# A change to a kernel

A Trainium2 kernel in raw Bass. Each change is traced through the code before it is run; then its result is given, and at the end why.

## The inputs

From the reference program:

~~~python
D_MODEL = 1024
BATCH = 1
SEQ = 512
DEPTH = 1
GRID_W = 64
MEM_LEN = 256
HEAD_DIM = 64
NA_HEADS = 8
NA_WIDTH = NA_HEADS * HEAD_DIM
CONV_WIDTH = D_MODEL - NA_WIDTH
MIX_WIDTH = NA_WIDTH + CONV_WIDTH
CONV_K = 3
NA_WIN_ROWS = 8
NA_WIN_COLS = 16
MEM_HEADS = 4
MEM_HEAD_DIM = 128
MEM_WIDTH = MEM_HEADS * MEM_HEAD_DIM
N_EXPERTS = 16
EC_CAPACITY_FACTOR = 2
EXPERT_FF = 2048
LN_EPS = 1e-5
DN_ALPHA = (2 * DEPTH) ** 0.25
DN_BETA = (8 * DEPTH) ** -0.25
kernel_name = "hybrid_na2d_shortconv_memxattn_ecmoe"
_drawn_inputs = setup_inputs
def setup_inputs(seed: int = 0) -> dict:
    key = jax.random.key(seed)
    ks = jax.random.split(key, 20)
    nrm = lambda k, shape, scale: jax.random.normal(k, shape, jnp.float32) * scale
    L = DEPTH
    return {
        "x": nrm(ks[0], (BATCH, SEQ, D_MODEL), 1.0),
        "mem": nrm(ks[1], (BATCH, MEM_LEN, D_MODEL), 1.0),
        "w_in": nrm(ks[2], (L, D_MODEL, 3 * NA_WIDTH + 3 * CONV_WIDTH), D_MODEL ** -0.5),
        "na_rpb": nrm(ks[3], (L, NA_HEADS, 2 * NA_WIN_ROWS - 1, 2 * NA_WIN_COLS - 1), 0.1),
        "conv_w": nrm(ks[4], (L, CONV_K, CONV_WIDTH), CONV_K ** -0.5),
        "w_mix_out": nrm(ks[5], (L, MIX_WIDTH, D_MODEL), MIX_WIDTH ** -0.5 * DN_BETA),
        "ln1_g": 1.0 + nrm(ks[6], (L, D_MODEL), 0.02),
        "ln1_b": nrm(ks[7], (L, D_MODEL), 0.02),
        "w_mem_q": nrm(ks[8], (L, D_MODEL, MEM_WIDTH), D_MODEL ** -0.5),
        "w_mem_k": nrm(ks[9], (L, D_MODEL, MEM_WIDTH), D_MODEL ** -0.5),
        "w_mem_v": nrm(ks[10], (L, D_MODEL, MEM_WIDTH), D_MODEL ** -0.5),
        "w_mem_out": nrm(ks[11], (L, MEM_WIDTH, D_MODEL), MEM_WIDTH ** -0.5 * DN_BETA),
        "ln2_g": 1.0 + nrm(ks[12], (L, D_MODEL), 0.02),
        "ln2_b": nrm(ks[13], (L, D_MODEL), 0.02),
        "w_router": nrm(ks[14], (L, D_MODEL, N_EXPERTS), D_MODEL ** -0.5),
        "w_exp_gate": nrm(ks[15], (L, N_EXPERTS, D_MODEL, EXPERT_FF), D_MODEL ** -0.5),
        "w_exp_up": nrm(ks[16], (L, N_EXPERTS, D_MODEL, EXPERT_FF), D_MODEL ** -0.5),
        "w_exp_down": nrm(ks[17], (L, N_EXPERTS, EXPERT_FF, D_MODEL), EXPERT_FF ** -0.5 * DN_BETA),
        "ln3_g": 1.0 + nrm(ks[18], (L, D_MODEL), 0.02),
        "ln3_b": nrm(ks[19], (L, D_MODEL), 0.02),
    }
def setup_inputs(seed=0):
    import zlib
    import numpy as np
    out = dict(_drawn_inputs(seed))
    spreads = {}
    factors = {'na_rpb': 8.0,
     'ln1_b': 2.804,
     'ln3_g': 24.741,
     'ln3_b': 24.153,
     'ln2_g': 2.678,
     'ln2_b': 3.719}
    for name, (base, spread) in spreads.items():
        noise = np.random.default_rng([zlib.crc32(name.encode()), seed]).standard_normal(out[name].shape)
        drawn = base * np.exp(spread * noise) if base else spread * noise
        out[name] = __import__('jax').numpy.asarray(drawn.astype(out[name].dtype))
    for name, factor in factors.items():
        out[name] = (out[name] * factor).astype(out[name].dtype)
    return out
~~~

## The kernel

This version passes the check below. Parts that the changes do not touch are left out, as marked.

~~~python
from contextlib import ExitStack
import concourse.bass as bass
import numpy as np
from concourse import mybir
F32 = mybir.dt.float32
F32R = mybir.dt.float32r
ALU = mybir.AluOpType
ACT = mybir.ActivationFunctionType
AX = mybir.AxisListType.X
P = 128
D, S, M = 1024, 512, 256
KT, TT, MT = D // P, S // P, M // P
GRID_W, ROWS = 64, S // 64
# ... lines 14 to 16 left out
MH = 4
E, CAP, FF = 16, 64, 2048
PAIRS = E // 2
ALPHA = float(2 ** 0.25)
EPS = 1e-5
FMIN = float(np.finfo(np.float32).min)
SLOT = 4096
SLOTS = 8
FIRST = 3
EXTRA = 8
EXTRAS = 2
CPE = 12
# ... lines 29 to 32 left out
C_ID, C_TRI, C_ONE, C_RANK, C_MASK = 0, 128, 256, 384, 448
C_N = C_MASK + 3 * 2 * 16
def shape_constants():
# ... lines 36 to 43 left out
    for kind, g in enumerate((0, 1, 3)):
# ... lines 45 to 60 left out
PIECES = 24
PIECE_CHUNK = [c for c in (0, 1, 2, 5, 6, 7) for _ in range(4)]
PIECE_PJ = list(range(12)) + list(range(PJ_C, PJ_OUT))
OUT_K = (4, 6, 0, 2)
OUT_ORDER = [(k + 4) % KT for k in range(KT)]
POOL_GROUPS, DVE_GROUPS = (0, 1, 4, 5), (2, 3, 6, 7)
# ... lines 67 to 74 stand in the diff
        def sb(name, *shape):
            return ctx.enter_context(nc.sbuf_tensor(name, [P, *shape], F32))
        def sem(name):
            return ctx.enter_context(nc.semaphore(name))
        ring = sb("ring", SLOTS * SLOT)
        res = sb("res", TT, D)
        xT = sb("xT", KT, S)
        yt = sb("yt", SLOT)
        work = sb("work", 6 * 512)
        kv = sb("kv", 2048)
        ln = sb("ln", 2, D)
# ... lines 86 to 88 left out
        stat = sb("stat", 96)
        def parts(name, tensor, at, *shape):
            return nc.alloc_sbuf_tensor_at(name, [P, *shape], F32R, offset=nc.lookup_mloc(tensor).addr + 4 * at)
# ... lines 92 to 94 left out
        y_hi = parts("y_hi", yt, 0, KT, S)
# ... lines 96 to 98 left out
        o_hi = parts("o_hi", yt, 2048, MH, S)
        o_lo = parts("o_lo", xT, 0, MH, S)
        mo_w = [parts("mo_hi", ring, SLOT, MH, D), parts("mo_lo", ring, 2 * SLOT, MH, D)]
# ... lines 102 to 107 left out
        mem_tok = yt[:, 0:2048].rearrange("p (t d) -> p t d", t=MT)
        rpb_win = ln[:, :, :].rearrange("p a d -> p (a d)").rearrange("p (h n) -> p h n", h=NAH)
        taps_out = yt[:, 2048:4096].rearrange("p (m t) -> p m t", m=4)
        cq = yt[:, 0:2048].rearrange("p (h t) -> p h t", h=MH)
# ... lines 112 to 115 left out
        vm = kv[:, 1024:2048].rearrange("p (a n) -> p a n", a=MT)
        ident = cst[:, C_ID:C_ID + P]
        y_acc = xT[:, :, :].rearrange("p k t -> p (k t)").rearrange("p (t d) -> p t d", t=TT)
        xeT = yt[:, 0:1024].rearrange("p (k n) -> p k n", k=KT)
        hidT = yt[:, 1024:1536].rearrange("p (s n) -> p s n", s=4)
        ye = yt[:, 1536:2560]
# ... lines 122 to 127 stand in the diff
        gate = kv[:, 64:128].rearrange("p (i t e) -> p i t e", i=PAIRS, t=TT)
        aff = kv[:, 128:192].rearrange("p (t e) -> p t e", t=TT)
        mask_tok = kv[:, 192:256].rearrange("p (t e) -> p t e", t=TT)
        afft, chosen, top8 = work[0:E, 0:512], work[0:E, 512:1024], work[0:E, 1024:1032]
        nmax = [stat[:, 2 * b:2 * b + 2] for b in range(2)]
        ssum = [stat[:, 4 + 2 * b:6 + 2 * b] for b in range(2)]
        rsum = [stat[:, 8 + 2 * b:10 + 2 * b] for b in range(2)]
        bn = stat[:, 12:24].rearrange("p (a n) -> p a n", a=2)
        mv = stat[:, 24:26]
        var_eps = stat[:, 26:27]
# ... lines 138 to 153 stand in the diff
        x_in = [sem(f"x_in{t}") for t in range(TT)]
        q_in = [sem(f"q_in{m}") for m in range(4)]
        ident_in, mem_in, cst_in, small_in = (sem(n) for n in ("ident_in", "mem_in", "cst_in", "small_in"))
        half_set = sem("half_set")
        rpb_padded, rpb_in = sem("rpb_padded"), sem("rpb_in")
        ln_in = sem("ln_in")
        pre_in = {s: sem(f"pre_in{s}") for s in sorted(set(PRE_SLOT))}
        x_turned, x_hi_kept, x_lo_kept = (sem(n) for n in ("x_turned", "x_hi_kept", "x_lo_kept"))
        hi_split, lo_split = sem("hi_split"), sem("lo_split")
        out_hi, out_lo_pool, out_lo_dve = sem("out_hi"), sem("out_lo_pool"), sem("out_lo_dve")
        mq_hi_split, mq_lo_split = sem("mq_hi_split"), sem("mq_lo_split")
        mo_hi_split, mo_lo_split, mem_hi = sem("mo_hi_split"), sem("mo_lo_split"), sem("mem_hi")
        att_hi, conv_gated, conv_hi, x1_hi = (sem(n) for n in ("att_hi", "conv_gated", "conv_hi", "x1_hi"))
        exp_in = [sem(f"exp_in{s}") for s in range(SLOTS)]
        extra_in = [sem(f"extra_in{n}") for n in range(EXTRAS)]
        half_in, y_started = sem("half_in"), sem("y_started")
        exp_used = sem("exp_used")
        turned = sem("turned")
        turn_kept = [sem(f"turn_kept{b}") for b in range(2)]
        projected = sem("projected")
        proj_kept = [sem(f"proj_kept{b}") for b in range(2)]
        scored = sem("scored")
        scores_kept = [sem(f"scores_kept{b}") for b in range(2)]
        pv_done = sem("pv_done")
        att_kept = [sem(f"att_kept{b}") for b in range(2)]
        zeroed, maxed, exped, probs_ready = (sem(n) for n in ("zeroed", "maxed", "exped", "probs_ready"))
        var_ready, gained, rstd_ready, normed, scaled, shifted, summed = (
            sem(n) for n in ("var_ready", "gained", "rstd_ready", "normed", "scaled", "shifted", "summed"))
        vec = sem("vec")
        logits_done, lmaxed, lexped, aff_ready, chosen_ready, ranked = (
            sem(n) for n in ("logits_done", "lmaxed", "lexped", "aff_ready", "chosen_ready", "ranked"))
        half_picked, picked, mixed, mix_kept = (sem(n) for n in ("half_picked", "picked", "mixed", "mix_kept"))
# ... lines 186 to 191 stand in the diff
        pre_src = [cols512(win, 0), cols512(win, 1), cols512(win, 2), cols512(w_mem_k[0], 0), cols512(w_mem_v[0], 0),
                   cols512(win, 4), cols512(win, 5), cols512(win, 3), cols512(wmo, 0), cols512(wmo, 1),
                   cols512(w_mem_q[0], 0), w_mem_out[0].rearrange("(k p) n -> p k n", p=P)]
        def pre_chunk(c):
            s = ring[:, PRE_SLOT[c] * SLOT:(PRE_SLOT[c] + 1) * SLOT]
# ... lines 197 to 206 left out
        def exp_slot(j, first):
            return (j + FIRST - (0 if first and j < EXTRA else EXTRAS)) % SLOTS
        def exp_chunk(j, first):
            if first and j == EXTRA:
                return xT[:, :, :].rearrange("p k t -> p (k t)").rearrange("p (k n) -> p k n", k=4)
            s = exp_slot(j, first)
            return ring[:, s * SLOT:(s + 1) * SLOT].rearrange("p (k n) -> p k n", k=4)
        scattered = [(0, slice(0, 1024), work[:, 2048:3072]), (1, slice(0, 1024), ye), (2, slice(0, 1024), kv[:, 1024:2048]),
                     (3, slice(0, 512), yt[:, 2560:3072]), (3, slice(512, 1024), kv[:, 512:1024])]
        def exp_rhs(j, first, k, c):
# ... lines 217 to 228 left out
        def _(sp):
            def load_pre(c):
                sp.dma_start(pre_chunk(c), pre_src[c]).then_inc(pre_in[PRE_SLOT[c]], 16)
            def load_exp(j, pair=0, first=True):
                landed = extra_in[0] if first and j == EXTRA else exp_in[exp_slot(j, first)]
                if j == CPP - 1:
                    for h, semaphore in enumerate((half_in, landed)):
# ... lines 236 to 238 left out
                sp.dma_start(exp_chunk(j, first), exp_src(pair, j)).then_inc(landed, 16)
            sp.dma_start(cst[:, 0:C_TRI], consts[:, 0:C_TRI]).then_inc(ident_in, 16)
            for t in range(TT):
                sp.dma_start(res[:, t, :], x[0, P * t:P * t + P, :]).then_inc(x_in[t], 16)
            for m in range(4):
                sp.dma_start(raw_piece(m), pre_src[0][:, :, P * m:P * m + P]).then_inc(q_in[m], 16)
            load_pre(1)
            load_pre(2)
            sp.wait_ge(lo_split, 4)
            load_pre(CH_MK)
            sp.wait_ge(lo_split, 8)
            load_pre(CH_MV)
            sp.wait_ge(lo_split, 12)
            load_pre(5)
            sp.wait_ge(projected, PJ_MV)
            load_pre(6)
            sp.wait_ge(projected, PJ_C)
            load_pre(7)
            for c, done in ((CH_OUT, 16), (CH_OUT + 1, 20)):
                sp.wait_ge(lo_split, done)
                load_pre(c)
            sp.wait_ge(projected, PJ_OUT)
            load_pre(CH_MQ)
            sp.wait_ge(projected, PJ_MQ)
            load_pre(CH_MO)
            sp.wait_ge(mq_lo_split, MQ_GROUPS)
            load_exp(0)
            load_exp(1)
            sp.wait_ge(mo_lo_split, MO_GROUPS)
            load_exp(2)
            sp.wait_ge(projected, PJ_MO)
            for m in range(3, 6):
                load_exp(m)
            sp.wait_ge(projected, PJ_MO + 8)
            load_exp(6)
            load_exp(7)
            sp.wait_ge(logits_done, 1)
            load_exp(EXTRA)
            for row, cols, room in scattered:
                sp.dma_start(room, exp_src(0, EXTRA + 1)[:, row, cols]).then_inc(extra_in[1], 16)
            for j in range(EXTRA + EXTRAS, CPP):
                first_lot = j < EXTRA + EXTRAS + SLOTS
                sp.wait_ge(exp_used, j - SLOTS + 1 - (EXTRAS if first_lot else 0))
                load_exp(j)
            with sp.Fori(1, PAIRS) as i:
# ... lines 284 to 294 stand in the diff
        def _(pool):
            nc.gpsimd.memset(neg_half, -0.5).then_inc(half_set, 1)
            for p in range(PIECES):
                pool.wait_ge(hi_split, p + 1)
                nc.gpsimd.tensor_tensor(piece[:, p % 2, 1, :, :], raw_piece(p), piece[:, p % 2, 0, :, :].bitcast(F32),
# ... lines 300 to 328 stand in the diff
                    pool.wait_ge(mq_hi_split, g + 1)
                    nc.gpsimd.tensor_tensor(mq_w[1][:, k, :], pre_chunk(CH_MQ)[:, k, :], mq_w[0][:, k, :].bitcast(F32),
                                            ALU.subtract).then_inc(mq_lo_split, 1)
                if n == TT - 1:
                    for h in range(MO_GROUPS):
# ... lines 334 to 339 stand in the diff
                act.dma_start(ln[:, 0, :], g.to_broadcast([P, D])).then_inc(ln_in, 16)
                act.dma_start(ln[:, 1, :], b.to_broadcast([P, D])).then_inc(ln_in, 16)
            def load_small():
                act.dma_start(mem_tok, mem[0].rearrange("(t p) d -> p t d", p=P)).then_inc(mem_in, 16)
                act.dma_start(cst[:, C_TRI:], consts[:, C_TRI:]).then_inc(cst_in, 16)
# ... lines 345 to 353 left out
            def load_bias():
                act.wait_ge(rpb_padded, 48)
                for r in range(ROWS):
                    src = bass.AP(rpb_pad.tensor, RPB_C * r, [[1, 16], [RPB_R * RPB_C, NAH], [1, seg]])
                    act.dma_start(rpb_win[16 * r:16 * r + 16, :, 0:seg], src).then_inc(rpb_in, 16)
            def split(p):
# ... lines 360 to 365 left out
                nc.scalar.activation(piece[:, p % 2, 0, :, :], raw_piece(p), ACT.Copy).then_inc(hi_split, 1)
# ... lines 367 to 370 left out
            def keep_proj(n, dst, width=512):
                act.wait_ge(projected, n + 1)
                nc.scalar.activation(dst, pj[n % 2][:, 0:width], ACT.Copy).then_inc(proj_kept[n % 2], 1)
            for n in range(2 * TT):
                t, a = divmod(n, 2)
                act.wait_ge(x_turned, n + 1)
                nc.scalar.activation(x_hi[:, 4 * a:4 * a + 4, P * t:P * t + P],
                                     px[n % 4][:, :].rearrange("p (a b) -> p a b", a=4), ACT.Copy).then_inc(x_hi_kept, 1)
# ... lines 379 to 381 left out
            for n in range(4):
# ... lines 383 to 386 left out
                for j in range(2):
                    h = slice(64 * j, 64 * j + 64)
                    last = nc.scalar.activation(qz[h, 2 * n + j, :].rearrange("p (g r c) -> p g r c", g=4, r=ROWS),
                                                pj[n % 2][h, :].rearrange("p (r g c) -> p g r c", r=ROWS, g=4),
                                                ACT.Copy, scale=NAD ** -0.5)
                last.then_inc(proj_kept[n % 2], 1)
# ... lines 393 to 398 left out
            for m in range(4):
# ... lines 400 to 406 left out
                nc.scalar.activation(uT[:, m, P:S].rearrange("p (a r x) -> p a r x", a=3, r=ROWS),
                                     src[:, :].rearrange("p (r c) -> p r c", r=ROWS)[:, :, 8:56]
                                     .rearrange("p r (a x) -> p a r x", a=3), ACT.Copy).then_inc(proj_kept[n % 2], 1)
# ... lines 410 to 416 left out
            def split_out(g):
                raw, hi, _ = out_group(g)
                nc.scalar.activation(hi, raw, ACT.Copy).then_inc(out_hi, 1)
            for u in range(NU):
# ... lines 421 to 423 left out
                for j in range(2):
                    nc.scalar.activation(pr[u % 2][:, j, :], sc[u % 2][:, j, :], ACT.Exp, bias=nmax[u % 2][:, j:j + 1],
                                         accum_out=ssum[u % 2][:, j:j + 1]).then_inc(exped, 1)
                if 4 <= u < NU - 2:
                    split(10 + u)
                for n in FILL[u]:
# ... lines 430 to 435 left out
                    elif n >= PJ_B:
                        act.wait_ge(conv_gated, n - PJ_B + 1)
                        nc.scalar.activation(y_hi[:, 4 + n - PJ_B, :], pj[n % 2][:, :], ACT.Copy).then_inc(conv_hi, 1)
# ... lines 439 to 461 left out
            for g in range(MQ_GROUPS):
                k = slice(2 * g, 2 * g + 2)
                nc.scalar.activation(mq_w[0][:, k, :], pre_chunk(CH_MQ)[:, k, :], ACT.Copy).then_inc(mq_hi_split, 1)
            def keep_x1(t):
                for a in range(2):
                    n = TN_X1 + 2 * t + a
                    act.wait_ge(turned, n + 1)
                    nc.scalar.activation(x_hi[:, 4 * a:4 * a + 4, P * t:P * t + P],
                                         pt[n % 2][:, :].rearrange("p (a b) -> p a b", a=4), ACT.Copy).then_inc(x1_hi, 1)
            def mem_exp(v):
# ... lines 472 to 474 left out
                for j in range(2):
                    nc.scalar.activation(pr[b][:, j, :], ps[b][:, M * j:M * j + M], ACT.Exp,
                                         bias=nmax[b][:, j:j + 1], scale=float(P) ** -0.5,
                                         accum_out=ssum[b][:, j:j + 1]).then_inc(exped, 1)
# ... lines 479 to 492 left out
            for h in range(MH):
                keep_proj(PJ_MQ + 4 + h, cq[:, h, 256:512], 256)
                nc.scalar.activation(mo_w[0][:, h, :], pre_chunk(CH_MO)[:, h, :], ACT.Copy).then_inc(mo_hi_split, 1)
            act.wait_ge(normed, TT)
# ... lines 497 to 505 left out
            keep_mem(MU - 1)
            for n in range(2 * TT - 1):
                t, a = divmod(n, 2)
                keep_turn(TN_X2 + n, xT[:, 4 * a:4 * a + 4, P * t:P * t + P])
            act.wait_ge(normed, 2 * TT)
# ... lines 511 to 517 stand in the diff
                        nc.scalar.activation(silu[g], bank[2 * g][:, :], ACT.Silu).then_inc(silu_done, 1)
                    for g in range(2):
                        act.wait_ge(hid_turned, i * 4 + (2 * e + g + 1))
# ... lines 521 to 543 stand in the diff
                if n >= 2:
                    pe.wait_ge(turn_kept[n % 2], n // 2)
                for a, (src, rows, cols) in enumerate(blocks):
                    mm = nc.tensor.transpose(pt[n % 2][0:cols, a * P:a * P + rows], src, ident[0:rows, 0:rows])
                mm.then_inc(turned, 1)
            def project(n, k, lhs, rhs, width=512):
                if n >= 2:
                    pe.wait_ge(proj_kept[n % 2], n // 2)
                for c in range(k):
                    mm = nc.tensor.matmul(pj[n % 2][:, 0:width], lhs(c), rhs(c), start=c == 0, stop=c == k - 1)
                mm.then_inc(projected, 1)
            def from_x(p):
# ... lines 556 to 565 left out
                for k in range(KT):
                    mm = nc.tensor.matmul(pj[n % 2][:, :], lo[:, k, :], x_hi[:, k, :], start=False, stop=k == KT - 1)
                mm.then_inc(projected, 1)
# ... lines 569 to 572 left out
            for t in range(TT):
                pe.wait_ge(x_in[t], 16)
                for a in range(2):
# ... lines 576 to 578 left out
                    for k in range(4):
                        mm = nc.tensor.transpose(px[n % 4][:, P * k:P * k + P],
                                                 res[:, t, P * (4 * a + k):P * (4 * a + k) + P], ident)
                    mm.then_inc(x_turned, 1)
# ... lines 583 to 608 left out
            def na_scores(u):
# ... lines 610 to 615 left out
                for j in range(2):
                    q = qz[:, 2 * hp + j, P * g:P * g + P]
                    for a in range(2):
                        mm = nc.tensor.matmul(ps[u % 2][:, M * j + P * a:M * j + P * a + P], q,
                                              key_tokens(kT[:, hp, :], (g + a) % 4), start=True, stop=True)
                mm.then_inc(scored, 1)
            def na_pv(u):
# ... lines 623 to 629 left out
                for j in range(2):
                    for a in range(2):
                        v = vp[:, (g + a) % 4, NAD * (2 * hp + j):NAD * (2 * hp + j) + NAD]
                        mm = nc.tensor.matmul(pv[hp % 2][64 * j:64 * j + 64, P * g:P * g + P], v,
# ... lines 634 to 646 left out
            def mix_out(t):
                for c in range(2):
                    n = PJ_OUT + 2 * t + c
                    pe.wait_ge(proj_kept[n % 2], n // 2)
                    for i, k in enumerate(OUT_ORDER):
# ... lines 652 to 665 left out
                        mm = nc.tensor.matmul(acc, yl, w[:, 0, k % 4, :], start=False, stop=i == KT - 1)
# ... lines 667 to 671 left out
            def mem_q(half):
                turns_kept(TN_X1 + 4 * half + 3)
                for h in range(MH):
                    n = PJ_MQ + 4 * half + h
                    pe.wait_ge(proj_kept[n % 2], n // 2)
                    for k in range(KT):
# ... lines 678 to 682 left out
                        mm = nc.tensor.matmul(acc, wl, xh, start=False, stop=k == KT - 1)
# ... lines 684 to 697 left out
            def mem_scores(v):
# ... lines 699 to 706 left out
                for j in range(2):
                    h = 2 * hp + j
                    mm = nc.tensor.matmul(ps[v % 2][:, M * j:M * j + M], cq[:, h, P * t:P * t + P], kmT[:, h, :],
                                          start=True, stop=True)
                mm.then_inc(scored, 1)
            def mem_pv(v):
# ... lines 713 to 716 left out
                for j in range(2):
                    for a in range(2):
                        mm = nc.tensor.matmul(pv[v % 2][:, P * j:P * j + P], vm[:, a, P * (2 * hp + j):P * (2 * hp + j) + P],
                                              prT[v % 2][:, 2 * j + a, :], start=a == 0, stop=a == 1)
                mm.then_inc(pv_done, 1)
            def mem_out(t):
# ... lines 723 to 726 left out
                for c in range(2):
                    n = PJ_MO + 2 * t + c
                    pe.wait_ge(proj_kept[n % 2], n // 2)
                    for h in range(MH):
# ... lines 731 to 735 left out
                        mm = nc.tensor.matmul(acc, ol, wh, start=False, stop=h == MH - 1)
                    mm.then_inc(projected, 1)
# ... lines 738 to 755 left out
            for t in range(TT):
# ... lines 757 to 759 left out
                for k in range(KT):
                    mm = nc.tensor.matmul(ps[0][:, E * t:E * t + E], xT[:, k, P * t:P * t + P], wr[:, k, :],
                                          start=k == 0, stop=k == KT - 1)
            mm.then_inc(logits_done, 1)
# ... lines 764 to 769 left out
            for back in range(TT):
                lhs = cst[:, C_ONE:C_ONE + P] if back else cst[:, C_TRI:C_TRI + P]
                mm = nc.tensor.matmul(ps[1][:, E * back:TT * E], lhs, flat_mask[:, 0:(TT - back) * E],
                                      start=back == 0, stop=back == TT - 1)
            mm.then_inc(ranked, 1)
            def gather(k0, k1):
                for k in range(k0, k1):
                    for t in range(TT):
                        mm = nc.tensor.matmul(pv[k // 4][:, P * (k % 4):P * (k % 4) + P], res[:, t, P * k:P * k + P],
                                              pick[:, t].rearrange("p e n -> p (e n)"), start=t == 0, stop=t == TT - 1)
                if k1 % 4 == 0:
                    mm.then_inc(mixed, 1)
            def expert_in(i, j, first):
                if first and EXTRA <= j < EXTRA + EXTRAS:
                    pe.wait_ge(extra_in[j - EXTRA], 16 * (1 if j == EXTRA else len(scattered)))
                elif first and j < EXTRA:
# ... lines 786 to 798 stand in the diff
                                                     ident)
                        mm.then_inc(mixed, 1)
                    for g in range(2):
                        if not first or e:
                            pe.wait_ge(hid_ready, i * 4 + (2 * e + g - 1))
                        for n in range(4):
                            j = CPE * e + 4 * g + n
                            if j == 0:
                                pe.wait_ge(mix_kept, i * MIX + 2)
                            if j == 1:
                                gather(5, 8)
                            if j == 2:
                                pe.wait_ge(mix_kept, i * MIX + 3)
                            expert_in(i, j, first)
                            for k in range(4):
                                kk = 4 * (n // 2) + k
                                for c in range(2):
                                    mm = nc.tensor.matmul(bank[2 * g + n % 2][64 * c:64 * c + 64, :],
# ... lines 817 to 830 stand in the diff
                                pe.wait_ge(half_in, i * 16 + 16)
                            else:
                                expert_in(i, j, first)
                            for s in range(4):
                                if j == CPP - 1 and s == 2:
                                    expert_in(i, j, first)
                                for n in range(2):
                                    mm = nc.tensor.matmul(bank[5][64 * n:64 * n + 64, :], hidT[:, s, 64 * c:64 * c + 64],
# ... lines 839 to 844 stand in the diff
                        pe.wait_ge(ye_kept, i * 4 + (3 + c))
                    pe.wait_ge(mix_kept, i * MIX + (c + 3 if c else 4))
                    mm = nc.tensor.matmul(pv[(c + 1) % 2][:, :], scat[:, t, :], ye[:, 512 * n:512 * n + 512],
# ... lines 848 to 855 stand in the diff
            def link(ins):
                links[0] += 1
                ins.then_inc(vec, 1)
                dve.wait_ge(vec, links[0])
            def keep_turn(n, dst):
# ... lines 861 to 864 left out
            for n in range(2 * TT):
# ... lines 866 to 868 left out
                nc.vector.tensor_tensor(x_lo[:, 4 * a:4 * a + 4, P * t:P * t + P],
                                        px[n % 4][:, :].rearrange("p (a b) -> p a b", a=4), hi, ALU.subtract)\
# ... lines 871 to 873 left out
            def window(u, a):
                hp, g = divmod(u, 4)
                v = rpb_win[:, 2 * hp, (ROWS - 1) * RPB_C + 31 - BIAS_AT[KIND[g]][a]:]
                return bass.AP(v.tensor, v.offset, [list(v.ap[0]), [BSEG, 2], [-RPB_C, ROWS], [-1, 16]])
            def col_mask(u, a):
                v = cst[:, C_MASK + 32 * KIND[u % 4] + 16 * a:]
                return bass.AP(v.tensor, v.offset, [list(v.ap[0]), [0, 2], [0, ROWS], [1, 16]])
            def by_chunk(v, a):
                return v.rearrange("p (j a r x) -> p j a r x", j=2, a=2, r=ROWS)[:, :, a]
            def normalise(u):
# ... lines 884 to 886 left out
                for j in range(2):
                    last = nc.vector.tensor_scalar(pr[b][:, j, :], pr[b][:, j, :], rsum[b][:, j:j + 1], None, ALU.mult)
                last.then_inc(probs_ready, 1)
# ... lines 890 to 905 left out
            for u in range(NU):
# ... lines 907 to 911 left out
                for a in range(2):
                    last = nc.vector.tensor_tensor(by_chunk(flat, a), by_chunk(ps[b][:, :], a), window(u, a), ALU.add)
                last.then_inc(scores_kept[b], 1)
                dve.wait_ge(scores_kept[b], u // 2 + 1)
                for a in range(2):
                    last = nc.vector.tensor_tensor(by_chunk(flat, a), by_chunk(flat, a), col_mask(u, a), ALU.add)
# ... lines 918 to 941 left out
            for g in DVE_GROUPS:
                raw, hi, lo = out_group(g)
                dve.wait_ge(out_hi, g + 1)
                nc.vector.tensor_tensor(lo, raw, hi.bitcast(F32), ALU.subtract).then_inc(out_lo_dve, 1)
                if g == 3:
                    att_low(3)
            def norm(buf, t, nth):
# ... lines 949 to 953 left out
                row = buf[:, t, :]
                nc.vector.scalar_tensor_tensor(row, row, mv[:, 0:1], ln[:, 0, :], ALU.subtract, ALU.mult).then_inc(gained, 1)
                dve.wait_ge(gained, nth + 1)
                dve.wait_ge(rstd_ready, nth + 1)
                nc.vector.scalar_tensor_tensor(row, row, rstd(t), ln[:, 1, :], ALU.mult, ALU.add).then_inc(normed, 1)
# ... lines 959 to 981 left out
            def mem_max(v):
# ... lines 983 to 986 left out
                nc.vector.tensor_scalar(nmax[b], nmax[b], float(P) ** -0.5, None, ALU.mult).then_inc(maxed, 1)
            mem_max(0)
            mem_max(1)
            def mem_low(v):
# ... lines 991 to 993 left out
                nc.vector.tensor_tensor(o_lo[at], pv[v % 2][:, 0:256].rearrange("p (j n) -> p j n", j=2),
                                        o_hi[at].bitcast(F32), ALU.subtract).then_inc(att_kept[v % 2], 1)
# ... lines 996 to 1021 left out
            link(nc.vector.tensor_reduce(lmax, lg, AX, ALU.max))
            nc.vector.tensor_tensor(aff, lg, per_tile(lmax), ALU.subtract).then_inc(lmaxed, 1)
            dve.wait_ge(lexped, 1)
            link(nc.vector.tensor_reduce(lsum, aff, AX, ALU.add))
            link(nc.vector.reciprocal(lrec, lsum))
            nc.vector.tensor_tensor(aff, aff, per_tile(lrec), ALU.mult).then_inc(aff_ready, 1)
            dve.wait_ge(aff_ready, 1)
            nc.vector.tensor_copy(gate.rearrange("p i t e -> p t i e"), aff.rearrange("p t (i e) -> p t i e", e=2))\
                .then_inc(mix_kept, 1)
# ... lines 1031 to 1033 left out
            for _ in range(CAP // 8):
                link(nc.vector.max(top8, afft))
                link(nc.vector.match_replace(afft, top8, afft, -1.0))
            nc.vector.tensor_scalar(chosen, afft, 0.0, None, ALU.is_lt).then_inc(chosen_ready, 1)
            dve.wait_ge(turned, TN_MASK + 1)
            nc.vector.tensor_copy(mask_tok, pt[TN_MASK % 2][:, :].rearrange("p (t n) -> p t n", t=TT)[:, :, 0:E])\
                .then_inc(turn_kept[TN_MASK % 2], 1)
            dve.wait_ge(ranked, 1)
            dve.wait_ge(turn_kept[TN_MASK % 2], TN_MASK // 2 + 1)
            link(nc.vector.tensor_tensor(rank.rearrange("p i t e -> p t i e"),
                                         ps[1][:, 0:TT * E].rearrange("p (t i e) -> p t i e", t=TT, e=2),
# ... lines 1045 to 1100 stand in the diff
    out = np.empty((E, CPE, P, 4, 1024), np.float32)
    for n in range(8):
        w = (gate, up)[n % 2][0].reshape(E, 2, 4, P, 2, 1024)
        out[:, n] = w[:, n % 4 // 2, :, :, n // 4].transpose(0, 2, 1, 3)
    out[:, 8:] = down[0].reshape(E, 4, 4, P, D).transpose(0, 1, 3, 2, 4)
    return out.reshape(E * CPE, P, SLOT)
def kernel(**inputs):
# ... lines 1108 to 1111 left out
    laid = {
        "w_exp": expert_chunks(*(np.asarray(inputs[f"w_exp_{w}"]) for w in ("gate", "up", "down"))),
# ... lines 1114 to 1123 left out
    args.append(nc.dram_tensor("out_0", [1, S, D], F32, kind="ExternalOutput").ap())
# ... lines 1125 to 1127 left out
~~~

## The check

Each version is built for the chip and then run in the instruction-level simulator with its race detector on. The run must end, and the outputs must be finite and agree with the reference within bounds. A version can fail by a data race, a semaphore race, a deadlock, NaN or inf, wrong values, a read of memory that it has not written, or a refusal by the build. The simulator fills memory that was never written with NaN and refuses most reads of bytes that still belong to an earlier tile.

## Change 1, to the kernel above

~~~diff
--- before.py
+++ after.py
@@ -67,8 +67,11 @@
 OUT_SLOT = ((1, 2), (4, 5))
 MQ_GROUPS = 4
 MO_GROUPS = MH
-STAT_TILES, SCALED_TILES = 3, 2
 MIX = 3 + 8
+LAST = PAIRS - 1
+TILE_BANKS = (3, 0, 1, 2)
+SUM_TILES = (1, 3)
+STORE_ORDER = (0, 2, 1, 3)
 def build(nc, x, mem, w_in, na_rpb, conv_w, w_mix_out, ln1_g, ln1_b, w_mem_q, w_mem_k, w_mem_v, w_mem_out,
           ln2_g, ln2_b, w_router, experts, ln3_g, ln3_b, consts, out):
     with ExitStack() as ctx:
@@ -122,6 +125,8 @@
         scat = yt[:, 2560:3072].rearrange("p (t n) -> p t n", t=TT)
         pick = yt[:, 3072:3584].rearrange("p (t e n) -> p t e n", t=TT, e=2)
         pick_g = yt[:, 3584:4096].rearrange("p (t e n) -> p t e n", t=TT, e=2)
+        last_scat = [scat, yt[:, 3072:3584].rearrange("p (t n) -> p t n", t=TT)]
+        last_y = [ye[:, 512 * e:512 * e + 512] for e in range(2)]
         silu = [work[:, 512 * b:512 * b + 512] for b in range(2)]
         hid = [work[:, 1024 + 512 * b:1536 + 512 * b] for b in range(2)]
         rank = kv[:, 0:64].rearrange("p (i t e) -> p i t e", i=PAIRS, t=TT)
@@ -138,16 +143,20 @@
         neg_half = stat[:, 28:29]
         def rstd(t):
             return stat[:, 44 + t:45 + t]
+        def last_var(t):
+            return stat[:, 60 + t:61 + t]
         def minus_mean(t):
             return stat[:, 48 + t:49 + t]
+        def tile_psum(t):
+            return two[TILE_BANKS[t]][:, :, :].rearrange("p a n -> p (a n)")
         def row_sq(t):
             return stat[:, 53 + t:54 + t]
-        row_sum = stat[:, 52:53]
         junk = work[:, 0:D]
         lmax = stat[:, 32:36]
         lsum = stat[:, 36:40]
         lrec = stat[:, 40:44]
-        bank = [ctx.enter_context(nc.psum_tensor(f"bank{n}", [P, 512], F32)) for n in range(8)]
+        two = [ctx.enter_context(nc.psum_tensor(f"bank{n}", [P, 2, 512], F32)) for n in range(4)]
+        bank = [two[n // 2][:, n % 2, :] for n in range(8)]
         pj, ps, pt, pv = bank[0:2], bank[2:4], bank[4:6], bank[6:8]
         px = pt + pv
         rpb_pad = nc.dram_tensor("rpb_pad", [RPB_N + 2 * RPB_PAD], F32, kind="Internal").ap()
@@ -186,6 +195,11 @@
         silu_done, hid_ready, hid_turned, hidT_kept, ye_kept = (
             sem(n) for n in ("silu_done", "hid_ready", "hid_turned", "hidT_kept", "ye_kept"))
         stored = sem("stored")
+        centred = sem("centred")
+        last_rstd = [sem(f"last_rstd{t}") for t in range(TT)]
+        var_summed, gained_pool, last_gained = sem("var_summed"), sem("gained_pool"), sem("last_gained")
+        scat_turned, scat_kept, last_ye, last_mixed, last_kept, tile_done = (
+            sem(n) for n in ("scat_turned", "scat_kept", "last_ye", "last_mixed", "last_kept", "tile_done"))
         def cols512(w, n):
             return w.rearrange("(k p) n -> p k n", p=P)[:, :, 512 * n:512 * n + 512]
         win, wmo = w_in[0], w_mix_out[0]
@@ -284,11 +298,8 @@
                 for j in range(CPP):
                     sp.wait_ge(exp_used, i * CPP + (j - SLOTS + 1))
                     load_exp(j, i, first=False)
-            for t in (0, 2, 1, 3):
-                if t < SCALED_TILES:
-                    sp.wait_ge(shifted, t + 1)
-                else:
-                    sp.wait_ge(normed, 2 * TT + t - SCALED_TILES + 1)
+            for n, t in enumerate(STORE_ORDER):
+                sp.wait_ge(normed, 2 * TT + n + 1)
                 sp.dma_start(out[0, P * t:P * t + P, :], y_acc[:, t, :]).then_inc(stored, 16)
             sp.wait_ge(stored, 16 * TT)
         @block.gpsimd
@@ -300,29 +311,22 @@
                                         ALU.subtract).then_inc(lo_split, 1)
             pool.wait_ge(half_set, 1)
             def inverse_std(n):
-                if 0 <= n - 2 * TT < STAT_TILES:
-                    pool.wait_ge(summed, 3 * (n - 2 * TT) + 3)
-                    pool.wait_ge(rstd_ready, n)
-                    nc.gpsimd.tensor_scalar(var_eps, row_sq(n - 2 * TT), 1.0 / D, EPS, ALU.mult, ALU.add).then_inc(var_ready, 1)
                 pool.wait_ge(var_ready, n + 1)
                 nc.gpsimd.tensor_tensor(rstd(n % TT), var_eps, neg_half, ALU.pow).then_inc(rstd_ready, 1)
-            def add_b(t):
-                pool.wait_ge(scaled, t + 1)
-                y = y_acc[:, t, :]
-                nc.gpsimd.tensor_tensor(y, y, ln[:, 1, :], ALU.add).then_inc(shifted, 1)
+            def last_inverse_std(n):
+                t = STORE_ORDER[n]
+                if t in SUM_TILES:
+                    pool.wait_ge(summed, 3 * SUM_TILES.index(t) + 3)
+                    nc.gpsimd.tensor_scalar(last_var(t), row_sq(t), 1.0 / D, EPS, ALU.mult, ALU.add).then_inc(var_summed, 1)
+                    pool.wait_ge(var_summed, SUM_TILES.index(t) + 1)
+                else:
+                    pool.wait_ge(var_ready, 2 * TT + t // 2 + 1)
+                nc.gpsimd.tensor_tensor(rstd(t), last_var(t), neg_half, ALU.pow).then_inc(last_rstd[t], 1)
             for g in POOL_GROUPS:
                 raw, hi, lo = out_group(g)
                 pool.wait_ge(out_hi, g + 1)
                 nc.gpsimd.tensor_tensor(lo, raw, hi.bitcast(F32), ALU.subtract).then_inc(out_lo_pool, 1)
-            for n in range(3 * TT):
-                if n == 2 * TT:
-                    pool.wait_ge(exp_used, EXTRA + 1)
-                    for a in range(2):
-                        nc.gpsimd.tensor_scalar(y_acc[:, 2 * a:2 * a + 2, :], res[:, 2 * a:2 * a + 2, :], ALPHA, None,
-                                                ALU.mult).then_inc(y_started, 1)
-                if n == 3 * TT - 1:
-                    for t in range(SCALED_TILES):
-                        add_b(t)
+            for n in range(2 * TT):
                 inverse_std(n)
                 for g in range(2 * n, min(2 * n + 2, MQ_GROUPS)):
                     k = slice(2 * g, 2 * g + 2)
@@ -334,6 +338,17 @@
                         pool.wait_ge(mo_hi_split, h + 1)
                         nc.gpsimd.tensor_tensor(mo_w[1][:, h, :], pre_chunk(CH_MO)[:, h, :],
                                                 mo_w[0][:, h, :].bitcast(F32), ALU.subtract).then_inc(mo_lo_split, 1)
+            pool.wait_ge(exp_used, EXTRA + 1)
+            for a in range(2):
+                nc.gpsimd.tensor_scalar(y_acc[:, 2 * a:2 * a + 2, :], res[:, 2 * a:2 * a + 2, :], ALPHA, None,
+                                        ALU.mult).then_inc(y_started, 1)
+            last_inverse_std(0)
+            last_inverse_std(2)
+            last_inverse_std(1)
+            pool.wait_ge(scaled, 1)
+            y = y_acc[:, SUM_TILES[0], :]
+            nc.gpsimd.tensor_tensor(y, y, ln[:, 0, :], ALU.mult).then_inc(gained_pool, 1)
+            last_inverse_std(3)
         @block.scalar
         def _(act):
             def load_ln(g, b):
@@ -511,7 +526,7 @@
             load_ln(ln3_g, ln3_b)
             act.wait_ge(lmaxed, 1)
             nc.scalar.activation(aff, aff, ACT.Exp).then_inc(lexped, 1)
-            with act.Fori(0, PAIRS) as i:
+            def experts(i, last=False):
                 for e in range(2):
                     for g in range(2):
                         act.wait_ge(exp_used, i * CPP + (CPE * e + 4 * g + 3))
@@ -521,23 +536,28 @@
                         nc.scalar.activation(hidT, bank[4][:, :].rearrange("p (s n) -> p s n", s=4), ACT.Copy)\
                             .then_inc(hidT_kept, 1)
                     act.wait_ge(exp_used, i * CPP + CPE * (e + 1))
+                    if last:
+                        nc.scalar.activation(last_y[e], bank[5][:, :], ACT.Copy).then_inc(last_ye, 1)
+                        continue
                     for n in range(2):
                         nc.scalar.activation(ye[64 * e:64 * e + 64, 512 * n:512 * n + 512],
                                              bank[5][64 * n:64 * n + 64, :], ACT.Copy).then_inc(ye_kept, 1)
-            for t in range(STAT_TILES):
-                act.wait_ge(mix_kept, PAIRS * MIX + 1 - 2 * (TT - 1 - t))
-                if t:
-                    act.wait_ge(summed, 3 * t)
-                nc.scalar.activation(junk, y_acc[:, t, :], ACT.Copy, accum_out=row_sum).then_inc(summed, 1)
-                act.wait_ge(summed, 3 * t + 1)
-                nc.scalar.activation(minus_mean(t), row_sum, ACT.Copy, scale=-1.0 / D).then_inc(summed, 1)
-                act.wait_ge(summed, 3 * t + 2)
-                nc.scalar.activation(junk, y_acc[:, t, :], ACT.Square, bias=minus_mean(t), accum_out=row_sq(t))\
-                    .then_inc(summed, 1)
-            for t in range(SCALED_TILES):
-                act.wait_ge(gained, 2 * TT + t + 1)
-                act.wait_ge(rstd_ready, 2 * TT + t + 1)
-                nc.scalar.activation(y_acc[:, t, :], y_acc[:, t, :], ACT.Copy, scale=rstd(t)).then_inc(scaled, 1)
+            with act.Fori(0, LAST) as i:
+                experts(i)
+            experts(LAST, last=True)
+            for n, t in enumerate(SUM_TILES):
+                act.wait_ge(tile_done, t + 1)
+                if n:
+                    act.wait_ge(summed, 3 * n)
+                nc.scalar.activation(junk, tile_psum(t), ACT.Copy, scale=-1.0 / D, accum_out=minus_mean(t)).then_inc(summed, 1)
+                act.wait_ge(summed, 3 * n + 1)
+                nc.scalar.activation(junk, tile_psum(t), ACT.Square, bias=minus_mean(t), accum_out=row_sq(t))\
+                    .then_inc(summed, 2)
+                if n == 0:
+                    nc.scalar.activation(y_acc[:, t, :], tile_psum(t), ACT.Identity, bias=minus_mean(t)).then_inc(centred, 1)
+                    act.wait_ge(centred, 1)
+                    act.wait_ge(last_rstd[t], 1)
+                    nc.scalar.activation(y_acc[:, t, :], y_acc[:, t, :], ACT.Copy, scale=rstd(t)).then_inc(scaled, 1)
         @block.tensor
         def _(pe):
             def turn(n, blocks):
@@ -786,13 +806,27 @@
                     pe.wait_ge(exp_in[exp_slot(j, first)], 16)
                 else:
                     pe.wait_ge(exp_in[exp_slot(j, first)], i * (16 * CPP // SLOTS) + 16 * ((j - EXTRA - EXTRAS) // SLOTS + 2))
-            def pair(i, first):
+            def turn_scat(e):
+                pe.wait_ge(picked, PAIRS + e)
+                for t in range(TT):
+                    mm = nc.tensor.transpose(pv[e][:, P * t:P * t + P], pick_g[:, t].rearrange("p e n -> p (e n)"), ident)
+                mm.then_inc(scat_turned, 1)
+            def last_scatter(e, t, to, start):
+                for n in range(2):
+                    h = slice(64 * n, 64 * n + 64)
+                    mm = nc.tensor.matmul(to[n], last_scat[e][h, t, :], last_y[e][h, :], start=start, stop=True)
+                return mm
+            def start_tile(t, halves=(0, 1)):
+                for n in halves:
+                    nc.tensor.matmul(two[TILE_BANKS[t]][:, n, :], ident, y_acc[:, t, 512 * n:512 * n + 512],
+                                     start=True, stop=False)
+            def pair(i, first=False, last=False):
                 pe.wait_ge(half_picked, i + 1)
                 pe.wait_ge(mix_kept, i * MIX + 1)
                 gather(0, 4)
                 gather(4, 5)
                 for e in range(2):
-                    if e:
+                    if e and not last:
                         pe.wait_ge(picked, i + 1)
                         for t in range(TT):
                             mm = nc.tensor.transpose(pv[0][:, P * t:P * t + P], pick_g[:, t].rearrange("p e n -> p (e n)"),
@@ -817,14 +851,32 @@
                                                           xeT[:, kk, 64 * e:64 * e + 64],
                                                           exp_rhs(j, first, k, c), start=kk == 0, stop=kk == KT - 1)
                             mm.then_inc(exp_used, 1)
-                    if e:
+                            if last and j == 2:
+                                turn_scat(0)
+                            if last and j == 6:
+                                turn_scat(1)
+                            if last and e and g == 0:
+                                if n == 0:
+                                    pe.wait_ge(last_ye, 1)
+                                    pe.wait_ge(scat_kept, 2)
+                                else:
+                                    pe.wait_ge(last_kept, 2 * n)
+                                last_scatter(0, n, pv, start=True).then_inc(last_mixed, 1)
+                            if last and j == CPE + 5:
+                                pe.wait_ge(last_kept, 2 * TT)
+                                start_tile(0)
+                    if e and not last:
                         pe.wait_ge(ye_kept, i * 4 + 2)
                     for g in range(2):
                         pe.wait_ge(hid_ready, i * 4 + (2 * e + g + 1))
                         for s in range(4):
                             mm = nc.tensor.transpose(bank[4][:, P * s:P * s + P], hid[g][:, P * s:P * s + P], ident)
                         mm.then_inc(hid_turned, 1)
+                        if last and e:
+                            start_tile(g + 1)
                         pe.wait_ge(hidT_kept, i * 4 + (2 * e + g + 1))
+                        if last and e and g:
+                            start_tile(3, (0,))
                         for c in range(2):
                             j = CPE * e + 8 + 2 * g + c
                             if j == CPP - 1:
@@ -839,6 +891,13 @@
                                                           exp_rhs(j, first, s, n),
                                                           start=(g, c, s) == (0, 0, 0), stop=(g, c, s) == (1, 1, 3))
                             mm.then_inc(exp_used, 1)
+                if last:
+                    pe.wait_ge(last_ye, 2)
+                    for t in range(TT):
+                        if t == TT - 1:
+                            start_tile(t, (1,))
+                        last_scatter(1, t, [bank[2 * TILE_BANKS[t] + n] for n in range(2)], start=False).then_inc(tile_done, 1)
+                    return
                 for c in range(2 * TT):
                     t, n = divmod(c, 2)
                     if c < 2:
@@ -848,8 +907,9 @@
                                           start=True, stop=True)
                     mm.then_inc(mixed, 1)
             pair(0, first=True)
-            with pe.Fori(1, PAIRS) as i:
-                pair(i, first=False)
+            with pe.Fori(1, LAST) as i:
+                pair(i)
+            pair(LAST, last=True)
         @block.vector
         def _(dve):
             links = [0]
@@ -1045,56 +1105,88 @@
                                          mask_tok.rearrange("p t (i e) -> p t i e", e=2), ALU.mult))
             ranks = cst[:, C_RANK:C_RANK + CAP]
             ranks = bass.AP(ranks.tensor, ranks.offset, [list(ranks.ap[0]), [0, 2 * TT], [1, CAP]])
-            with dve.Fori(0, PAIRS) as i:
+            def experts(i, last=False):
                 def by_slot(a):
                     v = a[:, bass.ds(i, 1)]
                     return bass.AP(v.tensor, v.offset, [list(v.ap[0]), [1, 2 * TT], [0, CAP]])
+                def gated_twice(e):
+                    v, w = pick[:, :, e:e + 1, :], gate[:, LAST, :, e:e + 1]
+                    nc.vector.tensor_tensor(
+                        pick_g, bass.AP(v.tensor, v.offset, [list(v.ap[0]), [2 * CAP, TT], [0, 2], [1, CAP]]),
+                        bass.AP(w.tensor, w.offset, [list(w.ap[0]), [2, TT], [0, 2], [0, CAP]]), ALU.mult).then_inc(picked, 1)
+                def keep_scat(e):
+                    dve.wait_ge(scat_turned, e + 1)
+                    nc.vector.tensor_copy(last_scat[e], pv[e][:, :].rearrange("p (t n) -> p t n", t=TT)).then_inc(scat_kept, 1)
+                def add_last(t):
+                    dve.wait_ge(last_mixed, t + 1)
+                    for n in range(2):
+                        y = y_acc[:, t, 512 * n:512 * n + 512]
+                        nc.vector.tensor_tensor(y, pv[n][:, :], y, ALU.add).then_inc(last_kept, 1)
                 one = pick.rearrange("p t e n -> p (t e) n")
                 one_g = pick_g.rearrange("p t e n -> p (t e) n")
                 dve.wait_ge(mix_kept, i * MIX + 1)
                 nc.vector.tensor_tensor(one, ranks, by_slot(rank), ALU.is_equal).then_inc(half_picked, 1)
                 dve.wait_ge(half_picked, i + 1)
-                nc.vector.tensor_tensor(one_g, one, by_slot(gate), ALU.mult).then_inc(picked, 1)
+                if last:
+                    gated_twice(0)
+                else:
+                    nc.vector.tensor_tensor(one_g, one, by_slot(gate), ALU.mult).then_inc(picked, 1)
                 for a in range(2):
                     dve.wait_ge(mixed, i * MIX + (a + 1))
                     nc.vector.tensor_copy(xeT[:, 4 * a:4 * a + 4, :], pv[a][:, :].rearrange("p (k n) -> p k n", k=4))\
                         .then_inc(mix_kept, 1)
+                if last:
+                    keep_scat(0)
+                    gated_twice(1)
                 for e in range(2):
-                    if e:
+                    if e and last:
+                        keep_scat(1)
+                        dve.wait_ge(y_started, 2)
+                    elif e:
                         dve.wait_ge(mixed, i * MIX + 3)
                         nc.vector.tensor_copy(scat, pv[0][:, :].rearrange("p (t n) -> p t n", t=TT)).then_inc(mix_kept, 1)
                     for g in range(2):
+                        if e and last and g == 0:
+                            for t in range(3):
+                                add_last(t)
                         dve.wait_ge(exp_used, i * CPP + (CPE * e + 4 * g + 4))
                         dve.wait_ge(silu_done, i * 4 + (2 * e + g + 1))
                         nc.vector.tensor_tensor(hid[g], bank[2 * g + 1][:, :], silu[g], ALU.mult).then_inc(hid_ready, 1)
+                        if e and last and g == 0:
+                            add_last(3)
+                if last:
+                    return
                 dve.wait_ge(y_started, 2)
                 for c in range(2 * TT):
                     t, n = divmod(c, 2)
                     dve.wait_ge(mixed, i * MIX + (c + 4))
                     y = y_acc[:, t, 512 * n:512 * n + 512]
                     nc.vector.tensor_tensor(y, pv[(c + 1) % 2][:, :], y, ALU.add).then_inc(mix_kept, 1)
-            dve.wait_ge(mix_kept, PAIRS * MIX + 1)
-            for t in range(TT):
-                row, n = y_acc[:, t, :], 2 * TT + t
-                if t >= STAT_TILES:
-                    for a in range(2):
-                        last = nc.vector.bn_stats(bn[:, a, :], y_acc[:, t, 512 * a:512 * a + 512])
-                    link(last)
-                    link(nc.vector.bn_aggr(mv, bn.rearrange("p a n -> p (a n)")))
-                    dve.wait_ge(rstd_ready, n)
-                    nc.vector.tensor_scalar(var_eps, mv[:, 1:2], EPS, None, ALU.add).then_inc(var_ready, 1)
-                    dve.wait_ge(ln_in, 32 * 3)
-                    nc.vector.scalar_tensor_tensor(row, row, mv[:, 0:1], ln[:, 0, :], ALU.subtract, ALU.mult)\
-                        .then_inc(gained, 1)
-                else:
-                    dve.wait_ge(summed, 3 * t + 3)
-                    dve.wait_ge(ln_in, 32 * 3)
-                    nc.vector.scalar_tensor_tensor(row, row, minus_mean(t), ln[:, 0, :], ALU.add, ALU.mult)\
-                        .then_inc(gained, 1)
-                if t >= SCALED_TILES:
-                    dve.wait_ge(gained, n + 1)
-                    dve.wait_ge(rstd_ready, n + 1)
-                    nc.vector.scalar_tensor_tensor(row, row, rstd(t), ln[:, 1, :], ALU.mult, ALU.add).then_inc(normed, 1)
+            with dve.Fori(0, LAST) as i:
+                experts(i)
+            experts(LAST, last=True)
+            dve.wait_ge(ln_in, 32 * 3)
+            def shift(t):
+                row = y_acc[:, t, :]
+                dve.wait_ge(last_rstd[t], 1)
+                nc.vector.scalar_tensor_tensor(row, row, rstd(t), ln[:, 1, :], ALU.mult, ALU.add).then_inc(normed, 1)
+            for n, t in enumerate((0, 2)):
+                dve.wait_ge(tile_done, t + 1)
+                for a in range(2):
+                    last = nc.vector.bn_stats(bn[:, a, :], two[TILE_BANKS[t]][:, a, :])
+                link(last)
+                link(nc.vector.bn_aggr(mv, bn.rearrange("p a n -> p (a n)")))
+                nc.vector.tensor_scalar(last_var(t), mv[:, 1:2], EPS, None, ALU.add).then_inc(var_ready, 1)
+                link(nc.vector.scalar_tensor_tensor(y_acc[:, t, :], tile_psum(t), mv[:, 0:1], ln[:, 0, :],
+                                                    ALU.subtract, ALU.mult))
+                shift(t)
+            dve.wait_ge(tile_done, TT)
+            dve.wait_ge(summed, 4)
+            link(nc.vector.scalar_tensor_tensor(y_acc[:, 3, :], tile_psum(3), minus_mean(3), ln[:, 0, :], ALU.add, ALU.mult))
+            dve.wait_ge(gained_pool, 1)
+            row = y_acc[:, SUM_TILES[0], :]
+            nc.vector.tensor_tensor(row, row, ln[:, 1, :], ALU.add).then_inc(normed, 1)
+            shift(3)
 _INS = ["x", "mem", "w_in", "na_rpb", "conv_w", "w_mix_out", "ln1_g", "ln1_b", "w_mem_q", "w_mem_k", "w_mem_v",
         "w_mem_out", "ln2_g", "ln2_b", "w_router", "w_exp", "ln3_g", "ln3_b"]
 def expert_chunks(gate, up, down):
~~~

### Trace

1. Hunks in order.
 - Constants: `LAST` = 7, `TILE_BANKS`, `SUM_TILES`, `STORE_ORDER`.
 - Views: `last_scat[1]` on yt 3072:3584 (the bytes of `pick`), `last_y` as halves of `ye`.
 - Stat columns: `last_var` at 60..63, `row_sum` gone. PSUM becomes four `[P, 2, 512]` tensors, with `bank` as views.
 - Fourteen semaphores added.
 - SP: stores wait on `normed` 9..12.
 - Pool: final statistics reorganised, one gain multiply.
 - ACT: last pair peeled, tiles 1 and 3 summed from PSUM.
 - PE: `turn_scat`, `last_scatter`, `start_tile`, last pair peeled.
 - DVE: `gated_twice`, `keep_scat`, `add_last`, new final norm.

2. Space and shapes. Each `two` tensor is 2 × 512 × 4 = 4096 bytes per partition, and four make 16 KiB, all of PSUM. `bank[n]` is `two[n // 2][:, n % 2, :]`, one 2 KiB bank each, so every matmul still targets one bank. The printed users slice it in two dimensions, which a view permits. A tally of the printed semaphores is about 108, below the 256 on the core, of which some are reserved.

3. Pick and scatter weights, last pair. `picked` gains 7 in the loop; `gated_twice(0)` makes 8, the value of `pe.wait_ge(picked, PAIRS + e)` for e=0. `gated_twice(1)` makes 9. Each writes one expert's gated pick into both 64-column halves (steps 128, 0, 1; gate step 2 over t). The transpose therefore has the same matrix on partitions 0-63 and 64-127. `last_y[e]` copies bank 5, which holds columns 0-511 on the low half and 512-1023 on the high half. `last_scatter` pairs half n with output n, so the arithmetic is right.

4. Does `last_scat[1]` destroy `pick` too early? Readers are `gather` (the last part at j=1), `gated_twice(0)` and `gated_twice(1)`. `keep_scat(1)` waits `scat_turned` 2, which PE raises at j=6, after its own gathers and after `picked` 9. Closed. `gated_twice(1)` overwrites `pick_g` only after `keep_scat(0)` waited `scat_turned` 1, so the transpose had read it.

5. Banks 6 and 7 in the last pair. At j=2 PE has waited `mix_kept` 7·11+3 = 80. The count starts at 1, is 78 after seven pairs, and two xeT copies make 80. Both banks are then free for the transposes. At j=12 PE waits `last_ye` 1 and `scat_kept` 2, and scatters tile 0. At j=13, 14, 15 it waits `last_kept` 2, 4, 6. DVE runs `add_last(0..2)` before the hid of g=0, giving 6, so the scatter at j=15 proceeds; `exp_used` reaches the 16 of this pair with the j=15 matmuls, ahead of that wait. DVE then makes hid and runs `add_last(3)` on `last_mixed` 4. PE at j=17 waits 8; at j=16 it waits `hid_ready` 28+2, from e=0, and not `last_kept`. No cycle. `add_last` rereads `y_acc` rows that DVE wrote in pair 6; `dve.wait_ge(mix_kept, 78)` covers those writes.

6. Accumulator starts. Tile 0 goes to banks 6,7 after `last_kept` 8. Tile 1 goes to banks 0,1 after `hid_ready` 31: DVE has read bank 1, and its `silu_done` wait covers bank 0. Tile 2 goes to banks 2,3 after 32. Tile 3 half 0 goes to bank 4 after `hidT_kept` 32; half 1 goes to bank 5 after `last_ye` 2. No later transpose or down matmul touches a started bank. Each start has `start=True` over 128 output rows, so the bits are set and `last_scatter(1, ...)` with `start=False` adds, as the Trainium skill's PSUM page describes. The two 64-row scatters go to different banks, so the row-tile warning there is not met between them. The full-row start shares row groups with them, and matmuls complete in program order.

7. Bank 5 before e=1: the dropped `ye_kept` wait is replaced by `last_ye` 1 at j=12, ahead of the down matmuls at j=20. The `ye` overwrite at e=0 follows `exp_used` 7·24+12, issued after pair 6's scatters. `xeT` and `hidT` waits are unchanged.

8. ACT statistics. `summed` goes 1, 3 for tile 1, then 4, 6 for tile 3. Waits are 1, 3, 4 on ACT, 3 and 6 on Pool, 4 on DVE; all match. The increment by 2 is unusual: the Trainium skill's constraint list says compute semaphores increment by 1. Its wording gives no refusal for a larger add, so a small doubt stays. The Copy with scale -1/D accumulates minus the mean, Square with that bias accumulates D times the variance, and Identity carries the per-partition bias. `junk` overlays `silu`, whose last DVE read precedes `tile_done` through `hid_ready`. Writes to `y_acc` row 1 follow `tile_done` 2, after PE's read.

9. Pool. `var_ready` is 8 after two norms; tile 0 makes 9 and tile 2 makes 10, equal to `2 * TT + t // 2 + 1`. Order is tiles 0, 1, 2, then `scaled`, then tile 3. Tile 1 depends only on ACT; tile 2 on DVE after `shift(0)`, which has `last_rstd[0]`. `scaled` needs `last_rstd[1]`, already given. No cycle. Does Pool read `ln[:, 0, :]` without `ln_in`? It waits `var_ready` 9, which DVE raises after `dve.wait_ge(ln_in, 32 * 3)` = 96, six DMAs. Closed transitively.

10. DVE finish. Tile 0 and tile 2: bn_stats over 512 each, linked; mv is read by `last_var`, and the next bn_aggr comes after `last_rstd`, which follows that read. `normed` goes 9, 10, 11, 12 for tiles 0, 2, 1, 3, matching `STORE_ORDER`. Tile 1 waits `gained_pool`. Each has one PSUM tensor input at most.

11. Tile 3: DVE waits `summed` 4 and reads `tile_psum(3)`, while ACT's Square of the same banks starts at that same count. Can they overlap? Nothing orders them, and the Trainium skill says reads against reads of one bank and quadrant collide on silicon. The bytes are only read, so no value dependence is broken. By durations, ACT reaches this Square after four passes of about 1.1 µs and one more for the mean, ending near 7 µs. DVE first does about 3.5 to 4 µs for each of tiles 0 and 2, arriving near 8 µs. Overlap is unlikely in the simulated schedule, but a detector that judges order alone and counts reads would object.

12. Names. The inner `experts` functions are local to the ACT and DVE blocks, and the build argument stays visible to the outer helpers. Whether stat 60..63 has another user lies in omitted lines.

13. Weighing. No deadlock, bad count or stale operand was found. The riskiest overlay, `last_scat[1]` on `pick`, is closed by `dve.wait_ge(scat_turned, e + 1)`. The one open place is the unordered pair of reads on banks 4 and 5, a possible bank conflict; next is the increment by 2. The forecast is a pass, with a bank conflict as the main alternative.

Verdict before the run: it passes the check (chance of passing: 72 in 100).

### Result

The version failed with a data race.

~~~text
PsumBankConflict: PSUM bank conflict (core 0): DVE READ(bank2) and the earlier Activation READ(bank2) both use PSUM bank 4, partitions 0-31, and nothing orders them: the earlier instruction is Activation instruction #319 and engine DVE is only synchronized with Activation instructions through #318.
Prior Instruction I-1010 : ACT Activation out=[dt.float32@work_set:[[3072, 128], [1, 1024]], dt.float32@stat_set+56:[[96, 128], [1, 1]]] in=[dt.float32@bank2_set:[[1024, 128], [1, 1024]], dt.float32@stat_set+51:[[96, 128], [1, 1]], 1, 0] func=ActivationFunctionType.Square  update:S[summed]+=2
Current Instruction I-4677 : DVE TensorScalarPtr wait:S[summed]>=4 out=[dt.float32@xT_set+3072:[[4096, 128], [1, 1024]]] in=[dt.float32@bank2_set:[[1024, 128], [1, 1024]], dt.float32@stat_set+51:[[96, 128], [1, 1]], dt.float32@ln_set:[[2048, 128], [1, 1024]]] op0=AluOpType.add reverse0=False op1=AluOpType.mult reverse1=False apply_transpose=False is_tensor_scalar_addr=False is_scalar_tensor_tensor=True is_tensor_tensor_scan=False negate_second_output=False  update:S[vec]++1
~~~

## Trying a fix

Step 11 found this. The earlier instruction #319 is ACT's tile 3 Square, which raises `summed` from 4 to 6; DVE's TensorScalarPtr waits only for 4, so it is ordered after #318, the mean Copy. A repair can wait for the Square's completion, 6.

~~~diff
--- before.py
+++ after.py
@@ -1182,5 +1182,5 @@
                 shift(t)
             dve.wait_ge(tile_done, TT)
-            dve.wait_ge(summed, 4)
+            dve.wait_ge(summed, 6)
             link(nc.vector.scalar_tensor_tensor(y_acc[:, 3, :], tile_psum(3), minus_mean(3), ln[:, 0, :], ALU.add, ALU.mult))
             dve.wait_ge(gained_pool, 1)
~~~

Only the Square's increment brings `summed` to 6, so every ACT read of banks 4 and 5 precedes the DVE read, and `minus_mean(3)` stays ready. ACT reaches that Square after `last_rstd[1]`, which Pool gives without needing DVE's tile 3, so no cycle appears. DVE's other final reads use banks 6, 7 and 2, 3, which ACT's sums do not touch. The remaining risk is a later hidden fault, likely small because few instructions follow. Chance of passing: 92 in 100.

The patched version passed the check.

The run confirms that waiting for `summed` 6 orders DVE's tile 3 read after ACT's Square and that no further fault shows; the patched version was not run on a chip. The patch cures the fault. It gives up the overlap of that Square with DVE's first operation on tile 3. No other place needs mending: ACT's sums read tiles 1 and 3, and DVE reads tiles 0 and 2 from other banks.

## Why change 1 failed

The deciding rule comes from the message and from the Trainium skill's page on PSUM: two engines on one bank and 32-partition quadrant collide, reads against reads included.

Before the change both engines read tile rows of `y_acc`, which is in SBUF, where no bank rule applies. DVE also waited `dve.wait_ge(summed, 3 * t + 3)`, the count raised by the Square of that tile.

On a chip the overlap raises `PSUM_COLLISION`, and colliding reads mostly return wrong data. Whether the two reads would meet in time there is not run; the code permits it.

The trace in hindsight. Step 11 found the exact pair and then set it aside: "Overlap is unlikely in the simulated schedule". It let estimated durations stand in for an order, although it had itself written "Nothing orders them", named the skill page's rule on two reads, and said that a detector judging order alone would object. `.then_inc(summed, 2)` on the Square beside `dve.wait_ge(summed, 4)` settled it before the run. Step 13 then ranked this certain gap below a pass.

Step 8 said of the waits on `summed`, "4 on DVE" among them, "all match"; the 4 covers only the value of `minus_mean(3)`, not the Square's read of the banks. Step 13's claim that no bad count was found is false for the same reason. It called `last_scat[1]` the riskiest overlay and rightly held it closed, as step 4 had shown. The doubt in step 8 about the increment of 2 did not come true: the message prints `S[summed]+=2`, and the patched version keeps it and passes. The tally in step 2, about 108 semaphores, depends on `PRE_SLOT`, whose values stand in an omitted line, and decided nothing.

To carry over. When two engines access one PSUM bank in the same 32-partition quadrant, reads included, check that for each pair of such accesses a wait orders the later one after the completion of the earlier one, not merely after the value it needs; estimated timing does not replace that order.
